# A change to a kernel

A Trainium2 kernel in Tile. Each change is traced through the code before it is run; then its result is given, and at the end why.

## The inputs

From the reference program:

~~~python
D_MODEL = 1024
BATCH = 1
SEQ = 256
DEPTH = 1
HEAD_DIM = 64
RWKV_HEADS = 8
RWKV_WIDTH = RWKV_HEADS * HEAD_DIM
MOBA_HEADS = 8
MOBA_WIDTH = MOBA_HEADS * HEAD_DIM
DECAY_LORA = 64
AAA_LORA = 64
GATE_LORA = 160
MOBA_BLOCK = 256
MOBA_TOPK = 3
Q_CHUNK = 64
ROT_DIM = HEAD_DIM // 4
ROPE_THETA = 500000.0
D_FF = 2816
CONV_WIDTH = 3
NORM_EPS = 1e-6
GN_EPS = 64e-5
N_BRANCH = 2
RWKV_IN = 3 * RWKV_WIDTH + DECAY_LORA + AAA_LORA + GATE_LORA
MOBA_IN = 3 * MOBA_WIDTH
GATE_IN = N_BRANCH * D_MODEL
IN_COLS = RWKV_IN + MOBA_IN + GATE_IN
kernel_name = 'hybrid_rwkv7_moba_convffn_block'
_drawn_inputs = setup_inputs
def setup_inputs(seed: int = 0) -> dict:
    key = jax.random.key(seed)
    ks = iter(jax.random.split(key, 32))
    L = DEPTH
    f32 = jnp.float32
    def nrm(shape, scale):
        return jax.random.normal(next(ks), shape, f32) * scale
    def unif(shape, lo, hi):
        return jax.random.uniform(next(ks), shape, f32, lo, hi)
    x = nrm((BATCH, SEQ, D_MODEL), 1.0)
    positions = jnp.broadcast_to(jnp.arange(SEQ, dtype=jnp.int32), (BATCH, SEQ))
    return {
        'x': x,
        'positions': positions,
        'norm1_g': 1.0 + nrm((L, D_MODEL), 0.02),
        'w_in': nrm((L, D_MODEL, IN_COLS), D_MODEL ** -0.5),
        'rwkv_mu': unif((L, RWKV_IN), 0.0, 1.0),
        'w_decay_up': nrm((L, DECAY_LORA, RWKV_WIDTH), 0.5 * DECAY_LORA ** -0.5),
        'decay_bias': unif((L, RWKV_WIDTH), -6.5, -1.5),
        'w_aaa_up': nrm((L, AAA_LORA, RWKV_WIDTH), 0.5 * AAA_LORA ** -0.5),
        'aaa_bias': nrm((L, RWKV_WIDTH), 0.1),
        'w_gate_up': nrm((L, GATE_LORA, RWKV_WIDTH), GATE_LORA ** -0.5),
        'rwkv_k_k': 0.85 + nrm((L, RWKV_WIDTH), 0.05),
        'rwkv_k_a': 1.0 + nrm((L, RWKV_WIDTH), 0.05),
        'rwkv_r_k': nrm((L, RWKV_HEADS, HEAD_DIM), 0.1),
        'rwkv_ln_g': 1.0 + nrm((L, RWKV_WIDTH), 0.02),
        'rwkv_ln_b': nrm((L, RWKV_WIDTH), 0.02),
        'q_norm_g': 1.0 + nrm((L, HEAD_DIM), 0.02),
        'k_norm_g': 1.0 + nrm((L, HEAD_DIM), 0.02),
        'w_branch_a': nrm((L, RWKV_WIDTH, D_MODEL), RWKV_WIDTH ** -0.5),
        'w_branch_b': nrm((L, MOBA_WIDTH, D_MODEL), MOBA_WIDTH ** -0.5),
        'w_out': nrm((L, D_MODEL, D_MODEL), D_MODEL ** -0.5),
        'norm2_g': 1.0 + nrm((L, D_MODEL), 0.02),
        'w_ffn_up': nrm((L, D_MODEL, 2 * D_FF), D_MODEL ** -0.5),
        'ffn_conv_w': nrm((L, CONV_WIDTH, D_FF), CONV_WIDTH ** -0.5),
        'ffn_conv_b': nrm((L, D_FF), 0.02),
        'w_ffn_down': nrm((L, D_FF, D_MODEL), D_FF ** -0.5),
    }
def setup_inputs(seed=0):
    import zlib
    import numpy as np
    out = dict(_drawn_inputs(seed))
    spreads = {}
    factors = {'norm1_g': 3.945,
     'w_decay_up': 8.0,
     'aaa_bias': 4.131,
     'rwkv_k_k': 30.566,
     'rwkv_k_a': 2.938,
     'rwkv_ln_g': 60.685,
     'rwkv_ln_b': 57.073,
     'q_norm_g': 29.251,
     'k_norm_g': 28.695,
     'norm2_g': 11.317,
     'ffn_conv_b': 16.134}
    for name, (base, spread) in spreads.items():
        noise = np.random.default_rng([zlib.crc32(name.encode()), seed]).standard_normal(out[name].shape)
        drawn = base * np.exp(spread * noise) if base else spread * noise
        out[name] = jnp.asarray(drawn.astype(out[name].dtype))
    for name, factor in factors.items():
        out[name] = (out[name] * factor).astype(out[name].dtype)
    return out
~~~

## The kernel

This version passes the check below. Parts that the changes do not touch are left out, as marked.

~~~python
import math
from contextlib import ExitStack
import numpy as np
import concourse.bass as bass
import concourse.tile as tile
from concourse import mybir
F32 = mybir.dt.float32
F32R = mybir.dt.float32r
I32 = mybir.dt.int32
AF = mybir.ActivationFunctionType
OP = mybir.AluOpType
AX = mybir.AxisListType
PSUM = bass.MemoryType.PSUM
DRAM = bass.MemoryType.DRAM
S = 256
D = 1024
H = 8
N = 64
CW = 512
DFF = 2816
RWKV_IN = 1824
MOBA0 = RWKV_IN
GATE0 = RWKV_IN + 3 * CW
ROT = 16
HALF = 8
NORM_EPS = 1e-6
GN_EPS = 64e-5
GATE_AT = 33
SLACK = {"chain": 1.7, "att": 1.4, "lv1": 2.5, "gn": 2.0}
DEC = math.exp(-0.5)
NEG = -3.0e38
def body(tc, x, positions, norm1_g, w_in, rwkv_mu, w_decay_up, decay_bias, w_aaa_up,
         aaa_bias, w_gate_up, k_k, k_a, r_k, ln_g, ln_b, q_norm_g, k_norm_g, w_branch_a,
         w_branch_b, w_out, norm2_g, w_up, conv_w, conv_b, w_down, out):
    nc = tc.nc
    act, dve, pool, pe = nc.scalar, nc.vector, nc.gpsimd, nc.tensor
    ctx = ExitStack()
    with ctx:
        cst = ctx.enter_context(tc.tile_pool(name="cst", bufs=1))
        wp = ctx.enter_context(tc.tile_pool(name="wp", bufs=1))
        sb = ctx.enter_context(tc.tile_pool(name="sb", bufs=1))
        ps = ctx.enter_context(tc.tile_pool(name="ps", bufs=1, space=PSUM))
        dr = ctx.enter_context(tc.tile_pool(name="dr", bufs=1, space=DRAM))
        joined = [False]
        NB4, NRAW, NHI, NLO = 10, 4, 4, 3
        def b8(name, shape):
            return sb.tile(shape, F32, name=name, tag="b8", bufs=5)
        def b4(name, shape=(128, 4, 256), dt=F32):
            return sb.tile(list(shape), dt, name=name, tag="b4", bufs=NB4)
        def by(name, shape=(128, 4, 256), dt=F32):
            return cst.tile(list(shape), dt, name=name, tag="by", bufs=4)
        def t1(name, shape=(128, 256), dt=F32):
            return sb.tile(list(shape), dt, name=name, tag="c1", bufs=8)
        def b2(name, shape, dt=F32):
            return sb.tile(shape, dt, name=name, tag="b2", bufs=9)
        def acc(name="acc"):
            return ps.tile([128, 512], F32, name=name, tag="acc", bufs=3)
        def chp(name="ch"):
            return ps.tile([128, 512], F32, name=name, tag="ch", bufs=3)
        def atp(name="at"):
            return ps.tile([128, 512], F32, name=name, tag="at", bufs=2)
        xr = x.rearrange("b s d -> (b s) d")
        def load_x():
            xs = []
            for t in range(2):
                xt = b4("x").rearrange("p a b -> p (a b)")
                for cs in (slice(0, 512), slice(512, 1024)):
                    nc.sync.dma_start(xt[:, cs], xr[t * 128:(t + 1) * 128, cs])
                xs.append(xt)
            return xs
        def rows(ap, n):
            return ap.rearrange("o d -> (o d)").rearrange("(n c) -> n c", c=128)
        p0 = t1("p0", (8, 128))
        p1 = t1("p1", (51, 128))
        mu1 = rwkv_mu[0]
        rk1 = r_k[0].rearrange("h n -> (h n)").rearrange("(n c) -> n c", c=128)
        x_sb = load_x()
        early = [b8("early", [128, 2, 1024]) for _ in range(2)]
        AR = b8("AR", [128, 16, 2, 64])
        ones = cst.tile([128, 512], mybir.dt.bfloat16, name="ones")
        idle = acc("idle")
        def keep_warm(n):
            for _ in range(n):
                pe.matmul(idle, ones[:, 0:128], ones, start=True, stop=True)
        jp = t1("jp", (128, 128), I32)
        jl = t1("jl", (128, 2, 64), I32)
        ident = cst.tile([128, 128], F32, name="ident")
        eps1 = cst.tile([128, 2], F32, name="eps1")
        warm = cst.tile([128, 1], F32, name="warm")
        gmask = cst.tile([128, 128], F32, name="gmask")
        bones = cst.tile([128, 128], F32, name="bones")
        bonr = cst.tile([128, 128], F32R, name="bonr")
        rowf = cst.tile([128, 1], F32, name="rowf")
        mhalf = cst.tile([128, 4], F32, name="mhalf")
        m16 = cst.tile([128, 64], F32, name="m16")
        m32 = cst.tile([128, 64], F32, name="m32")
        cmask = cst.tile([128, 128], F32, name="cmask")
        rst = cst.tile([128, 4 * S], mybir.dt.bfloat16, name="rst")
        def late_consts():
            pool.memset(rst, 1.0)
            pool.memset(rst.rearrange("p (c i) -> p c i", i=64)[:, :, 0:1], 0.0)
            pool.memset(mhalf, -0.5)
            pool.memset(bones, 0.0)
            for q in range(2):
# ... lines 105 to 115 left out
                    pool.memset(m32[32 * q:32 * q + 32, 0:32], 1.0)
        def masks():
            dve.tensor_reduce(rowf, ident.rearrange("p (a b c) -> p a b c", a=4, b=2)[:, :, 1, :],
                              axis=AX.XY, op=OP.add)
            dve.tensor_scalar(m16, m16, rowf, None, op0=OP.mult)
        par = cst.tile([128, 59], F32, name="par")
        cpar = cst.tile([128, 88], F32, name="cpar")
        G1, MU, DB, AB, KK_, KA, RK, LG, LB, G2 = 0, 8, 23, 27, 31, 35, 39, 43, 47, 51
        omm = cst.tile([128, 15], F32, name="omm")
        omka = cst.tile([128, 4], F32, name="omka")
        def late_params():
            pt = atp("pt")
            pe.transpose(pt[:, 0:51], p1, ident[:51, :51])
            dve.tensor_copy(par[:, 8:59], pt[:, 0:51])
            dve.tensor_scalar(omm, par[:, MU:MU + 15], -1.0, 1.0, op0=OP.mult, op1=OP.add)
            dve.tensor_scalar(omka, par[:, KA:KA + 4], -1.0, 1.0, op0=OP.mult, op1=OP.add)
        def col(i):
            return par[:, i:i + 1]
        wdu = cst.tile([128, CW], F32, name="wdu")
        cst.tile([128, 848], F32, name="gap")
        gqk = cst.tile([128, 2, 64], F32, name="gqk")
        posi = sb.tile([128, 2], I32, name="posi")
        loads, at_ = [], 0
        for r, n in ((mu1[0:1792].rearrange("(n c) -> n c", c=128), 14),
                     (bass.AP(tensor=mu1.tensor, offset=mu1.offset + 1792, ap=[[32, 1], [0, 4], [1, 32]]), 1),
                     (rows(decay_bias, 4), 4), (rows(aaa_bias, 4), 4), (rows(k_k, 4), 4), (rows(k_a, 4), 4),
                     (rk1, 4), (rows(ln_g, 4), 4), (rows(ln_b, 4), 4), (rows(norm2_g, 8), 8)):
            dst = p1[at_:at_ + n]
            loads.append((dst if at_ != 14 else dst.rearrange("n (r c) -> n r c", c=32), r))
            at_ += n
        loads += [(wdu[0:64], w_decay_up[0]), (wdu[64:128], w_aaa_up[0])]
        for i, g in enumerate((q_norm_g, k_norm_g)):
            loads.append((gqk[:, i], bass.AP(tensor=g.tensor, offset=g.offset, ap=[[0, 128], [1, 64]])))
        loads.append((posi, positions[0].rearrange("(t p) -> p t", p=128)))
        def small_loads(n):
            for _ in range(n):
                nc.gpsimd.dma_start(*loads.pop(0))
        last_exp = []
        trig = cst.tile([128, 2, 2, HALF], F32, name="trig")
        def rope_tables():
            ang = sb.tile([128, 2, 2, HALF], F32, name="ang")
            posf = sb.tile([128, 2], F32, name="posf")
            dve.tensor_copy(posf, posi)
            inv = sb.tile([128, HALF], F32, name="inv")
            fr = (500000.0 ** (-np.arange(HALF) / HALF)).astype(np.float32)
            for i in range(HALF):
                dve.memset(inv[:, i:i + 1], float(fr[i]))
            for t in range(2):
                dve.tensor_scalar(ang[:, 0, t], inv, posf[:, t:t + 1], None, op0=OP.mult)
            turns = sb.tile([128, 2, 2, HALF], F32, name="turns")
            MAGIC = 12582912.0
            dve.tensor_scalar(turns[:, 0], ang[:, 0], 1.0 / (2 * math.pi), None, op0=OP.mult)
            dve.tensor_scalar(turns[:, 1], turns[:, 0], 0.25, None, op0=OP.add)
            dve.tensor_scalar(turns, turns, MAGIC, None, op0=OP.add)
            dve.tensor_scalar(turns, turns, MAGIC, None, op0=OP.subtract)
            c1 = 6.28125
            c2 = float(np.float32(round((2 * math.pi - c1) * 2 ** 20) / 2 ** 20))
            c3 = 2 * math.pi - c1 - c2
            dve.tensor_copy(ang[:, 1], ang[:, 0])
            for c in (c1, c2, c3):
                dve.scalar_tensor_tensor(ang, turns, -c, ang, op0=OP.mult, op1=OP.add)
            dve.tensor_scalar(ang[:, 1], ang[:, 1], math.pi / 2, None, op0=OP.add)
            dve.tensor_scalar(ang, ang, 3.1415925, -3.1415925, op0=OP.min, op1=OP.max)
            with tc.issue_after(last_exp[0]):
                act.activation(trig, ang, AF.Sin)
        queue, raws, halves, ready = [], [], [], []
        nlo = [1]
        def load_next(first=False, into=None):
            if queue:
                ap = queue.pop(0)
                raw = wp.tile([128, 1024], F32, name="raw", tag="raw", bufs=NRAW) if into is None else into
                if ap is None:
                    nc.sync.dma_start(raw[:, 0:CW], w_gate_up[0, 0:128])
                    for r in range(4):
                        nc.sync.dma_start(raw[32 * r:32 * r + 32, CW:2 * CW], w_gate_up[0, 128:160])
                    raws.append((raw, 2, CW))
                    return
                k, c = ap.shape[1], ap.shape[2]
                rv = raw[:, :k * c].rearrange("p (k c) -> p k c", k=k)
                for ks in ((slice(0, 2), slice(2, 4)) if first else (slice(0, k),)):
                    nc.sync.dma_start(rv[:, ks], ap[:, ks])
                raws.append((raw, k, c))
        def spread(t, k, c):
            v = t[:, :k * c]
            if c >= 128:
                return v
            return v.rearrange("p (k c) -> p k c", k=k)[:, :, None, :].to_broadcast([128, k, 128 // c, c])
        def wide(t, k, c):
            v = t[:, :k * max(c, 128)]
            return v if c >= 128 else v.rearrange("p (k r c) -> p k r c", k=k, c=c)
        nhi = [0]
        def split_hi():
            if raws:
                nhi[0] += 1
                eng = dve if nhi[0] in (4, 5, 6) else act
                raw, k, c = raws.pop(0)
                hi = wp.tile([128, 1024], F32R, name="whi", tag="whi", bufs=NHI)
                if eng is act:
                    act.copy(wide(hi, k, c), spread(raw, k, c))
                else:
                    eng.tensor_copy(wide(hi, k, c), spread(raw, k, c))
                halves.append((raw, hi, k, c))
        def split_lo(eng=dve):
            if halves:
                raw, hi, k, c = halves.pop(0)
                n = k * max(c, 128)
                lo = wp.tile([128, 1024], F32R, name="wlo", tag="wlo", bufs=NLO)
                eng.tensor_tensor(wide(lo, k, c), spread(raw, k, c), wide(hi, k, c).bitcast(F32), op=OP.subtract)
                ready.append((hi[:, :n].rearrange("p (k c) -> p k c", k=k),
                              lo[:, :n].rearrange("p (k c) -> p k c", k=k)))
                nlo[0] += 1
                if not NRAW < nlo[0] <= NRAW + 4:
                    load_next()
        taken = [2]
        def weights(n=1):
            w = ready.pop(0)
            taken[0] += 1
            for _ in range(n):
                split_lo()
                split_hi()
            return w
        win = w_in[0].rearrange("(k p) c -> p k c", p=128)
        def run(gen):
            for _ in gen:
                pass
        def wst(o, n, xh, xl):
            nk, k0 = xh.shape[1], 0
            while k0 < nk:
                wh, wl = weights()
                kb = wh.shape[1]
                for m in range(n):
                    om, ms = o[:, m * 256:m * 256 + 256], slice(m * 128, m * 128 + 128)
                    for k in range(kb):
                        pe.matmul(om, wh[:, k, ms], xh[:, k0 + k], start=k0 + k + m == 0, stop=False,
                                  skip_group_check=True)
                        pe.matmul(om, wh[:, k, ms], xl[:, k0 + k], start=False, stop=False,
                                  skip_group_check=True)
                    for k in range(kb):
                        pe.matmul(om, wl[:, k, ms], xh[:, k0 + k], start=False,
                                  stop=k0 + k == nk - 1 and m == n - 1, skip_group_check=True)
                    yield 0.33 * kb, 0
                k0 += kb
        def xst(ps_, xh, xl, ahead=False):
            nk, k0 = xh.shape[1], 0
            kb = 1024 // ps_[0].shape[1]
            while k0 < nk:
                wh, wl = weights({nk - 2 * kb: 2, nk - kb: 0}.get(k0, 1) if ahead else 1)
                kb = wh.shape[1]
                for t in range(2):
                    ts = slice(t * 128, t * 128 + 128)
                    for k in range(kb):
                        K = k0 + k
                        pe.matmul(ps_[t], xh[:, K, ts], wh[:, k], start=K == 0, stop=False)
                        pe.matmul(ps_[t], xl[:, K, ts], wh[:, k], start=False, stop=False)
                    for k in range(kb):
                        K = k0 + k
                        pe.matmul(ps_[t], xh[:, K, ts], wl[:, k], start=False, stop=K == nk - 1)
                    yield 0.65 * kb, 0
                k0 += kb
        wb = [wa_[0].rearrange("(k p) c -> p k c", p=128) for wa_ in (w_branch_a, w_branch_b)]
        wo = w_out[0].rearrange("(k p) c -> p k c", p=128)
        wu = w_up[0].rearrange("(k p) c -> p k c", p=128)
        wd = w_down[0].rearrange("(k p) c -> p k c", p=128)
        def kh(ap, c0, n):
            kb = 1024 // n
            return [ap[:, k:k + kb, c0:c0 + n] for k in range(0, ap.shape[1], kb)]
        queue += kh(win, 1536, 256)
        for c, n in ((512, 256), (768, 256), (0, 256), (256, 256), (MOBA0, CW), (1024, 256), (1280, 256),
                     (MOBA0 + CW, CW), (GATE0 + D, 256), (MOBA0 + 2 * CW, CW), (GATE0 + D + 256, 256),
                     (GATE0 + D + 512, 256), (GATE0 + D + 768, 256)):
            queue += [win[:, k:k + 1, 1792:2336] for k in range(8)] if c == MOBA0 else kh(win, c, n)
        for j in range(4):
            queue += kh(win, GATE0 + 256 * j, 256)
        for br in (1, 0):
            for j in range(4):
                queue += kh(wb[br], 256 * j, 256)
        WCUT = (0, 512, 1024)
        for c0, c1 in zip(WCUT, WCUT[1:]):
            queue += kh(wo, c0, c1 - c0)
        for j in range(11):
            queue += kh(wu, 256 * j, 256) + kh(wu, DFF + 256 * j, 256)
            if j:
                queue += [wd[:, 2 * j - 2:2 * j - 1, :], wd[:, 2 * j - 1:2 * j, :]]
        queue += [wd[:, 20:21, :], wd[:, 21:22, :]]
        queue.insert(GATE_AT, None)
        hx = cst.tile([128, 4144], F32R, name="hx", tag="hx")[:, 48:4144]
        hx = hx.rearrange("p (k a s) -> p k a s", k=8, a=2)
        hh, hl = hx[:, :, 0], hx[:, :, 1]
        def first_steps():
            for i in range(NRAW):
                load_next(i == 0)
            for t in early:
                for i in range(2):
                    load_next(into=t[:, i])
            dve.memset(ones, 1.0)
            dve.memset(eps1[:, 0:1], NORM_EPS)
            dve.memset(eps1[:, 1:2], GN_EPS)
            keep_warm(8)
            nc.scalar.dma_start(p0, rows(norm1_g, 8))
            pool.iota(jp, pattern=[[1, 128]], base=0, channel_multiplier=-1)
            pool.tensor_scalar(ident, jp, 0.0, None, op0=OP.is_equal)
            for q in range(2):
                pool.iota(jl[64 * q:64 * q + 64], pattern=[[0, 2], [1, 64]], base=0, channel_multiplier=-1)
            small_loads(11)
            act.activation(warm, eps1[:, 0:1], AF.Sqrt)
            ss = sb.tile([128, 2, 2], F32, name="ss1")
            rs = sb.tile([128, 2], F32, name="rs1")
            pt = atp("pt")
            pts = [f("xt").rearrange("p (k t c) -> p k t c", k=2, t=2) for f in (acc, acc, chp, chp, chp, atp, atp)]
            def at(k):
                return pts[min(k, 6)][:, k // 7]
            for t in range(2):
                xn = [b2("xn1", [128, 512]) for _ in range(2)]
                for hf in range(2):
                    act.activation(xn[hf], x_sb[t][:, hf * 512:hf * 512 + 512], AF.Square,
                                   accum_out=ss[:, t, hf:hf + 1])
                    if hf == 0:
                        dve.tensor_scalar(ss[:, t, 0:1], ss[:, t, 0:1], 1.0 / D, NORM_EPS,
                                          op0=OP.mult, op1=OP.add)
                act.activation(rs[:, t:t + 1], ss[:, t, 1:2], AF.Sqrt, scale=1.0 / D, bias=ss[:, t, 0:1])
                dve.reciprocal(rs[:, t:t + 1], rs[:, t:t + 1])
                for hf in range(2):
                    src = x_sb[t][:, hf * 512:hf * 512 + 512]
                    if t and hf:
                        act.activation(xn[hf], src, AF.Copy, scale=rs[:, t:t + 1])
                    else:
                        dve.tensor_scalar(xn[hf], src, rs[:, t:t + 1], None, op0=OP.mult)
                if t == 0:
                    pe.transpose(pt[:, 0:8], p0, ident[:8, :8])
                    keep_warm(3)
                    dve.tensor_copy(par[:, 0:8], pt[:, 0:8])
                for k in range(8):
                    pe.transpose(at(k)[:, t], xn[k // 4][:, k % 4 * 128:k % 4 * 128 + 128], ident)
                if t == 0:
                    keep_warm(4)
            def high(k):
                act.activation(hh[:, k], at(k).rearrange("p t c -> p (t c)"), AF.Copy, scale=col(G1 + k))
            def low(k):
                dve.scalar_tensor_tensor(hl[:, k], at(k).rearrange("p t c -> p (t c)"), col(G1 + k),
                                         hh[:, k].bitcast(F32), op0=OP.mult, op1=OP.subtract)
            def tiles(nm):
                return wp.tile([128, 1024], F32R, name=nm, tag=nm, bufs=NHI if nm == "whi" else NLO)
            raw, _, _ = raws.pop(0)
            hi, lo = tiles("whi"), tiles("wlo")
            hs = [slice(i * 512, i * 512 + 512) for i in range(2)]
            dve.tensor_copy(hi[:, hs[0]], raw[:, hs[0]])
            pool.tensor_copy(hi[:, hs[1]], raw[:, hs[1]])
            for k in range(4):
                high(k)
            for i in range(2):
                pool.tensor_tensor(lo[:, hs[i]], raw[:, hs[i]], hi[:, hs[i]].bitcast(F32), op=OP.subtract)
            load_next()
            small_loads(len(loads))
            for k in range(4):
                low(k)
            raw1, k1, c1 = raws.pop(0)
            hi1 = tiles("whi")
            act.copy(hi1[:, hs[0]], raw1[:, hs[0]])
            dve.tensor_copy(hi1[:, hs[1]], raw1[:, hs[1]])
            halves.append((raw1, hi1, k1, c1))
            nhi[0] += 1
            for k in range(4, 8):
                high(k)
                low(k)
            split_lo()
            split_hi()
            split_lo()
            split_hi()
            p = acc()
            ws = [(hi.rearrange("p (k c) -> p k c", k=4), lo.rearrange("p (k c) -> p k c", k=4)), ready.pop(0)]
            def first(K, lo_, xx):
                w = ws[K // 4][lo_]
                for m in range(2):
                    pe.matmul(p[:, m * 256:m * 256 + 256], w[:, K % 4, m * 128:m * 128 + 128], xx[:, K],
                              start=not lo_ and K + m == 0 and xx is hh, stop=bool(lo_) and K == 7 and m == 1,
                              skip_group_check=True)
            def both(k0, k1):
                for K in range(k0, k1):
                    first(K, 0, hh)
                    first(K, 0, hl)
            both(0, 4)
            first(0, 1, hh)
            first(1, 1, hh)
            both(4, 6)
            first(2, 1, hh)
            first(3, 1, hh)
            both(6, 8)
            for K in range(4, 8):
                first(K, 1, hh)
            late_params()
            act.activation(warm, eps1[:, 0:1], AF.Sigmoid)
            late_consts()
            return p
        E = mybir.EngineType
        with tc.manual_schedule(engines={E.PE, E.Activation, E.DVE, E.Pool}):
            p = first_steps()
        def shift(dst, p, i):
            act.activation(dst, p, AF.Copy, scale=omm[:, i:i + 1])
            dve.scalar_tensor_tensor(dst[:, 1:S], p[:, 0:S - 1], col(MU + i), dst[:, 1:S],
                                     op0=OP.mult, op1=OP.add)
        def proj2():
            p = acc()
            yield from wst(p, 2, hh, hl)
            return p
        def now(gen):
            while True:
                try:
                    next(gen)
                except StopIteration as e:
                    return e.value
        xwa = t1("xwa")
        xg = b2("xg", [128, 2, S])
        shift(xwa, p[:, 0:256], 12)
        act.activation(xwa[0:64], xwa[0:64], AF.Tanh)
        shift(xg[:, 0], p[:, 256:512], 13)
        def flat(t):
            return t.rearrange("p a b -> p (a b)")
        def ch16(t):
            return t.rearrange("p a (c i) -> p (a c) i", i=64)
        def ch4(t):
            return t.rearrange("p a (c i) -> p a c i", i=64)
        def bsl(q):
            return slice(64 * (1 - q), 64 * (1 - q) + 64)
        def half(q):
            return slice(64 * q, 64 * q + 64)
        zs = {}
        done = {}
        xgs = []
        between = []
        yah = []
        PAR = ((0, half(0)), (1, half(1)))
        QA = ((0, 0), (1, 1), (0, 1), (1, 0))
        def gslot(ct, c=0):
            return 8 * (ct % 2) + 4 * (ct // 2) + c
        def proj4(nm, i0):
            z = b4("z" + nm)
            for j in range(2):
                p = yield from proj2()
                for i in range(2):
                    shift(z[:, 2 * j + i], p[:, i * 256:(i + 1) * 256], i0 + 2 * j + i)
                while between:
                    between.pop()()
            zs[nm] = z
        def need(nm, d):
            while nm not in d:
                yield 0, 0.5
        def settle(p):
            for q, hs in PAR:
                pe.matmul(p[hs, 256:320], ident[hs, hs], ident[hs, hs], start=True, stop=True)
        def chain():
# ... lines 466 to 479 left out
            L = by("L")
            dve.tensor_tensor_scan(flat(L), rst, flat(sg), 0.0, op0=OP.mult, op1=OP.add)
            e2, e3 = sg, L
            act.activation(flat(e2), flat(L), AF.Exp, scale=-DEC)
            last_exp.append(act.activation(flat(e3), flat(L), AF.Exp, scale=DEC).ins)
            for ct in range(4):
                act.activation(kp[:, ct], av[:, ct], AF.Identity, scale=col(KA + ct),
                               bias=omka[:, ct:ct + 1])
            PC = cst.tile([128, 4, 4], F32, name="PC")
# ... lines 489 to 493 left out
            for ct in range(4):
                act.activation(sq[:, ct], zk[:, ct], AF.Square, scale=col(KK_ + ct))
            yield 0, 4.5
            p = [chp("pss") for _ in range(2)]
# ... lines 498 to 526 left out
            KB = cst.tile([128, 2112], F32, name="KB", tag="KB")
            def kbv(q, a):
                return KB[:, 64 * q:64 * q + 2048].rearrange("p (u a i) -> p u a i", a=2, i=64)[:, :, a]
            def kb(q, u):
                return KB[half(q), 128 * u + 64 * q:128 * u + 64 * q + 128]
            dve.scalar_tensor_tensor(AR[:, :, 0, 1:64], ch16(kk)[:, :, 1:64], -1.0,
                                     ch16(e2)[:, :, 0:63], op0=OP.mult, op1=OP.mult)
            act.activation(AR[:, :, 0, 0], ch16(kk)[:, :, 0], AF.Copy, scale=-1.0)
            yield 0, 2.0
            bb = av
# ... lines 537 to 546 left out
            G = [b8(f"G{q}", [128, 16, 128]) for q in range(2)]
            d1 = dr.tile([128, 256], F32, name="d1")
            d2 = dr.tile([8, 2, 16, 256], F32, name="d2")
            Tb = sb.tile([128, 16, 16], F32, name="Tb")
            def banks(nm):
                return [[(chp if j else atp)(nm) for _ in range(2)] for j in range(2)]
# ... lines 553 to 580 left out
            with tc.issue_after(last_g):
# ... lines 582 to 584 left out
                act.copy(flat(bph), flat(bp))
                dve.tensor_tensor(flat(bpl), flat(bp), flat(bph).bitcast(F32), op=OP.subtract)
                act.copy(xgh[:, 0], xg[:, 0])
                dve.tensor_tensor(xgl, xg[:, 0], xgh[:, 0].bitcast(F32), op=OP.subtract)
            xgs.append(xgh)
            for q, hs in PAR:
                for b in range(4):
# ... lines 592 to 599 left out
            tmp = sb.tile([128, 64], F32, name="tmp")
# ... lines 601 to 609 left out
            X = b8("X", [128, 2, 16, 64])
            pool.memset(X, 0.0)
            def to_x(eng, side, x, us_, src):
                b = src[1]
                q0 = bsl(side).start + 16 * b
                eng.dma_start(X[q0:q0 + 16, x, us_, 16 * b:16 * b + 16],
                              d2[4 * src[0] + b, x, src[2]].rearrange("u (i n) -> i u n", i=16))
            for q in range(2):
                for b in range(4):
                    to_x(nc.sync, q, 0, slice(0, 16), (q, b, slice(0, 16)))
            for q in range(2):
                for b in range(4):
                    for a in range(2):
                        to_x((nc.sync, nc.gpsimd)[a], a, 1, slice(8 * q, 8 * q + 8), (q, b, slice(8 * a, 8 * a + 8)))
            yield from need("v", zs)
            zv = zs["v"]
            VU = b8("VU", [128, 4, 2, 4, 64])
# ... lines 627 to 647 left out
            def bank(nm):
                return chp(nm).rearrange("p (u n) -> p u n", u=8)
            def level(side, w, v):
                return v.rearrange("p u (b c) -> p u b c", c=2 * w)[:, :, :, side * w:side * w + w]
            def half_bank(nm, w, pool_=chp):
                return pool_(nm)[:, 0:256].rearrange("p (u b c) -> p u b c", u=8, c=w)
            def zeros():
                P = [b2("P", [128, 8, 64]) for _ in range(2)]
                for t in P:
                    pool.memset(t, 0.0)
                return P
            def below(w):
                p = [half_bank("pp", w) for _ in range(2)]
                for i in range(8):
                    for q, a in QA:
                        u = 8 * a + i
                        pe.matmul(p[q][bsl(a), i], G[q][bsl(q), u, 0:64], level(0, w, X[bsl(q), 0, u:u + 1])[:, 0],
                                  start=True, stop=True)
                return p
            def masked(P, p, mk, w):
                m = level(0, w, mk[:, None, :])
                dve.tensor_tensor(level(0, w, P), p, m.to_broadcast([128, 8, 32 // w, w]), op=OP.mult)
            def added(side, g, p, w):
                v = level(side, w, X[:, side, 8 * g:8 * g + 8])
                dve.tensor_tensor(v, v, p, op=OP.add)
            def plain(P, w):
                p = [half_bank("px", w) for _ in range(2)]
                for i in range(8):
                    for q, a in QA:
                        pe.matmul(p[a][bsl(q), i], X[bsl(a), 1, 8 * q + i], level(0, w, P[q][bsl(a), i:i + 1])[:, 0],
                                  start=True, stop=True)
                return p
            def turned_(q, P, w):
                p = [half_bank("px", w, f) for f in (chp, acc)]
                for i in range(8):
                    for a in range(2):
                        u = 8 * q + i
                        pe.matmul(p[i % 2][bsl(a ^ i % 2), i // 2], P[bsl(a), i],
                                  level(1, w, X[bsl(a), 1, u:u + 1])[:, 0], start=True, stop=True)
                return p
            def crossed(q, p, w):
                v = level(1, w, X[:, 1, 8 * q:8 * q + 8:2])
                dve.tensor_tensor(v, v, p[0][:, 0:4], op=OP.add)
                for a in range(2):
                    v = level(1, w, X[bsl(a), 1, 8 * q + 1:8 * q + 8:2])
                    dve.tensor_tensor(v, v, p[1][bsl(1 - a), 0:4], op=OP.add)
# ... lines 694 to 700 left out
            for j in range(2):
# ... lines 702 to 714 left out
                for i in range(2):
                    ct = 2 * j + i
                    pgi = pg[:, i * 256:i * 256 + 256]
                    act.activation(A1[:, ct], pgi, AF.Copy, scale=col(LG + ct))
                    dve.scalar_tensor_tensor(bon[:, ct], bon[:, ct], col(LB + ct), pgi,
                                             op0=OP.add, op1=OP.mult)
            A2 = bon
            yield 0, 2.8
            P = zeros()
# ... lines 724 to 747 left out
            def group_norm():
                for c in range(4):
# ... lines 750 to 752 left out
                    st = sb.tile([128, 3, 4], F32, name="st", tag="st", bufs=2)
# ... lines 754 to 759 left out
                    dve.tensor_reduce(st[:, 1], sq2, axis=AX.X, op=OP.add)
                    marks.append(dve.tensor_scalar(st[:, 1], st[:, 1], N * GN_EPS, None, op0=OP.add))
                    pool.tensor_tensor(st[:, 2], st[:, 1], mhalf, op=OP.pow)
                    yield 0, 1.6
# ... lines 764 to 778 left out
                    act.copy(yah_[:, :, cs], yf)
                    dve.tensor_tensor(yal[:, :, cs], yf, yah_[:, :, cs].bitcast(F32), op=OP.subtract)
                    yield 0.5, 2.0
            threads.insert(1, ["gn", group_norm(), 0.0])
            joined[0] = True
            St = None
            for c in range(4):
                pb_ = [chp("pb").rearrange("p (b a n) -> p b a n", b=4, a=2) for _ in range(2)]
                pz, pu, py = ([p[:, b] for p in pb_] for b in range(3))
                if St is not None:
                    for j in range(2):
                        for q, a in QA:
# ... lines 791 to 798 left out
                    for q in range(2):
                        zadd = dve.tensor_tensor(Z0[:, q, c], pz[q], Z0[:, q, c], op=OP.add)
                    zadds.append(zadd)
                    yield 0.8, 2.0
                for j in range(2):
                    for q, a in QA:
                        pe.matmul(pu[a][bsl(q), j], X[bsl(a), 1, 8 * q + 4 * j + c], Z0[bsl(a), q, c, j],
                                  start=St is None and j == 0, stop=False, skip_group_check=True)
                for a in range(2):
                    act.copy(VU[bsl(0), c, 0, a:4:2], pu[a][bsl(0)])
                    dve.tensor_copy(VU[bsl(1), c, 1, a:4:2], pu[a][bsl(1)])
                yield 0.6, 2.3
                if c < 3:
# ... lines 812 to 817 left out
                    pcb = PC[:, :, c][:, :, None].to_broadcast([128, 4, 64])
                    if St is None:
                        firsts.append(dve.tensor_tensor(Sn, pS[:, 0:4], pcb, op=OP.mult))
                    else:
                        dve.tensor_tensor(Sn, pS[:, 0:4], St, op=OP.add)
# ... lines 823 to 839 left out
        def finish_qk(ps_, i, t):
# ... lines 841 to 848 left out
            r2 = sb.tile([128, 8], F32, name="r2", tag="r2", bufs=2)
            dve.tensor_reduce(r2, s2.rearrange("p (h n) -> p h n", h=8), axis=AX.X, op=OP.add)
            act.activation(r2, r2, AF.Sqrt, scale=1.0 / N, bias=eps1[:, 0:1])
            dve.reciprocal(r2, r2)
            nh = 8 // len(ps_)
# ... lines 854 to 858 left out
            ro = sb.tile([128, 4, 8, HALF], F32, name="ro", tag="ro", bufs=2)
# ... lines 860 to 865 left out
            dve.tensor_tensor(ro[:, 3], y1, sn, op=OP.mult)
            dve.tensor_tensor(y1, ro[:, 0], ro[:, 1], op=OP.subtract)
            dve.tensor_tensor(y2, ro[:, 2], ro[:, 3], op=OP.add)
        def flat3(t):
            return t.rearrange("p h n -> p (h n)")
        def attention():
            qkT = []
            for i in range(2):
# ... lines 874 to 882 left out
                yield (0.6, 4.2) if i == 0 else (0.6, 1.0)
                qkT.append(dT)
            qT, kT = qkT
            sc0 = by("sc", (128, 8, 128))
            sc1 = cst.tile([128, 2112], F32, name="sc1", tag="KB")[:, 0:2048].rearrange("p (h k) -> p h k", k=256)
# ... lines 888 to 902 left out
            def softmax(t, j, nh, sc):
                nk = 128 * (t + 1)
                mx = sb.tile([128, nh], F32, name="mx", tag="mx", bufs=2)
                most = dve.tensor_reduce(mx, sc, axis=AX.X, op=OP.max)
                dve.tensor_scalar(mx, mx, -0.125, None, op0=OP.mult)
                sm = sb.tile([128, nh], F32, name="sm", tag="sm", bufs=3)
                for h in range(nh):
                    act.activation(sc[:, h], sc[:, h], AF.Exp, scale=0.125, bias=mx[:, h:h + 1],
                                   accum_out=sm[:, h:h + 1])
                sums.append(sm)
                return most
            def normed(i, behind, also):
                t, j, nh, sc = parts[i]
                with tc.issue_after(behind.ins), tc.issue_after(also.ins):
                    dve.reciprocal(sums[i], sums[i])
                    dve.tensor_tensor(sc, sc, sums[i][:, :, None].to_broadcast([128, nh, 128 * (t + 1)]), op=OP.mult)
            def turned_w(t, j, nh, sc):
                pTs = [b2("pT", [128, 512]) for _ in range(2)]
                pp = [atp("ppt").rearrange("p (g i c) -> p g i c", g=2, i=4) for _ in range(2)]
                for g in range(2):
                    for i in range(4):
                        h, b = g * nh // 2 + i // (t + 1), i % (t + 1)
                        for q, hs in PAR:
                            pe.transpose(pp[q][:, g, i], sc[hs, h, b * 128:b * 128 + 128], ident[hs, hs])
                for g in range(2):
                    for q in range(2):
                        act.copy(pTs[g].rearrange("p (i q c) -> p i q c", i=4, q=2)[:, :, q], pp[q][:, g])
                return pTs
            def weighted(t, pTs):
                po = (atp if t else acc)("po").rearrange("p (i c) -> p i c", i=4)
                for ct in range(4):
                    for b in range(t + 1):
                        for q, hs in PAR:
                            n = (2 * ct + q) * (t + 1) + b
                            pe.matmul(po[hs, ct], qkv[2][:, b, 2 * ct + q],
                                      pTs[n // 4][:, n % 4 * 128:n % 4 * 128 + 128],
                                      start=ct + b == 0, stop=ct == 3 and b == t, skip_group_check=True)
                hv = ybh[:, :, t * 128:t * 128 + 128]
                act.copy(hv, po)
                dve.tensor_tensor(ybl[:, :, t * 128:t * 128 + 128], po, hv.bitcast(F32), op=OP.subtract)
            for i, part in enumerate(parts):
                scores(*part)
# ... lines 945 to 966 left out
        def gates(br, j):
            if j % 2 == 0:
                gt2 = b4("gt", (128, 2, 512))
                gts[br][j:j + 2] = gt2[:, 0], gt2[:, 1]
            p = yield from proj2()
            tanhs.append(act.activation(gts[br][j], p, AF.Tanh, scale=0.5).ins)
        mhl = []
        def branch(br, yh, yl):
            for j in range(4):
# ... lines 976 to 979 left out
                if br == 0:
                    mh, ml = mhl
                    dve.tensor_tensor(gt, gt, gts[1][j], op=OP.add)
                    hv = mh[:, 2 * j:2 * j + 2].rearrange("p a c -> p (a c)")
                    act.activation(hv, gt, AF.Copy, scale=0.5)
                    dve.scalar_tensor_tensor(ml[:, 2 * j:2 * j + 2].rearrange("p a c -> p (a c)"),
                                             gt, 0.5, hv.bitcast(F32), op0=OP.mult, op1=OP.subtract)
        def bulk():
            yield from proj4("k", 4)
            yield from proj4("r", 0)
            def attention_input(i):
                qkv.append(b4("qkv", (128, 2, 8, 64)))
                ps_ = [acc(), acc()]
                yield from xst(ps_, hh, hl)
                for t in range(2):
                    finish_qk([ps_[t]], i, t)
            def queries():
                qkv.append(b4("qkv", (128, 2, 8, 64)))
                pa, pb = [acc(), acc()], chp("pq")
                for k in range(8):
# ... lines 1000 to 1011 left out
                def turn():
                    p = chp("pxg")
                    for t in range(2):
                        pe.transpose(p[:, t * 128:t * 128 + 128], xt[:, t].rearrange("p a c -> p (a c)"), ident)
                    shift(xg[:, 1], p[:, 0:256], 14)
                between.append(turn)
                for t in range(2):
                    finish_qk([pa[t][:, 32:288], pb[:, t * 256:t * 256 + 256]], 0, t)
            def gate_input():
                while not xgs:
                    yield 0, 0.5
                xgh = xgs[0]
                with tc.issue_after(tanhs[0]):
                    act.activation(xg[:, 1], xg[:, 1], AF.Tanh, scale=0.5)
                act.activation(xgh[:, 1], xg[:, 1], AF.Copy, scale=0.5, bias=0.5)
                dve.tensor_scalar(xg[:, 1], xg[:, 1], 0.5, 0.5, op0=OP.mult, op1=OP.add)
                for r in (32, 96):
                    ws = slice(r, r + 32)
                    dve.tensor_tensor(xgh[ws, 1], xg[ws, 1], xgh[ws, 1].bitcast(F32), op=OP.subtract)
            while not last_exp:
                yield 0, 0.5
# ... lines 1033 to 1049 left out
        while threads:
            th = next((h for h in threads if h[2] <= now_t), None)
            if th is None:
                th = min(threads, key=lambda h: h[2])
                now_t = th[2]
# ... lines 1055 to 1064 left out
        p2 = t1("p2", (88, 128))
        nc.gpsimd.dma_start(p2[0:66], conv_w[0].rearrange("w (n c) -> (w n) c", c=128))
        nc.gpsimd.dma_start(p2[66:88], rows(conv_b, 22))
        mhl += [sb.tile([128, 8, S], F32R, name=n, tag="b8", bufs=5) for n in ("mh", "ml")]
        run(branch(0, *yah))
        mh, ml = mhl
        hx = cst.tile([128, 4144], F32R, name="hx", tag="hx")[:, 0:4096]
# ... lines 1072 to 1074 left out
        ss = sb.tile([128, 2, 2], F32, name="ss2")
        rs = sb.tile([128, 2], F32, name="rs2")
        rsb = t1("rsb")
        def turned(k0, k1):
            for k in range(k0, k1, 2):
                p = (chp if k < 6 else atp)("xt").rearrange("p (k t c) -> p k t c", k=2, t=2)
                for t in range(2):
                    for i in range(2):
                        pe.transpose(p[:, i, t], x_sb[t][:, (k + i) * 128:(k + i) * 128 + 128], ident)
                for i in range(2):
                    pk = p[:, i].rearrange("p t c -> p (t c)")
                    a = act.activation(hh[:, k + i], pk, AF.Copy, scale=col(G2 + k + i)).ins
                    d = dve.scalar_tensor_tensor(hl[:, k + i], pk, col(G2 + k + i), hh[:, k + i].bitcast(F32),
                                                 op0=OP.mult, op1=OP.subtract).ins
                pool.tensor_copy(h2[k // 4][:, k % 4:k % 4 + 2], hh[:, k:k + 2].bitcast(F32))
            return a, d
        for i, (c0, c1) in enumerate(zip(WCUT, WCUT[1:])):
            cs = slice(c0, c1)
            ps_ = [acc()[:, 0:c1 - c0] for _ in range(2)]
            run(xst(ps_, mh, ml, c1 == D))
            for t in range(2):
                dve.tensor_tensor(x_sb[t][:, cs], x_sb[t][:, cs], ps_[t], op=OP.add)
            mid = turned(c0 // 128, c1 // 128)
            with tc.issue_after(mid[0]):
                for t in range(2):
                    junk = b2("junk", [128, 512])
                    act.activation(junk[:, 0:c1 - c0], x_sb[t][:, cs], AF.Square, accum_out=ss[:, t, i:i + 1])
        def token_scale():
            rx = t1("rx2", (128, 2, 128))
            p = chp("prs")
            for t in range(2):
                dve.tensor_reduce(rs[:, t:t + 1], ss[:, t], axis=AX.X, op=OP.add)
            act.activation(rs, rs, AF.Sqrt, scale=1.0 / D, bias=eps1[:, 0:1])
            dve.reciprocal(rs, rs)
            dve.tensor_copy(rx, rs[:, :, None].to_broadcast([128, 2, 128]))
# ... lines 1110 to 1128 left out
        def summed(dst, p):
            dve.tensor_reduce(dst, p.rearrange("p (a s) -> p s a", a=2), axis=AX.X, op=OP.add)
# ... lines 1131 to 1145 left out
        for j in range(11):
# ... lines 1147 to 1159 left out
            for m in range(2):
                n = 2 * j + m
                pm = an[:, m]
                cv = t1("cv")
                act.activation(cv, pm, AF.Identity, scale=cpar[:, 44 + n:45 + n],
                               bias=cpar[:, 66 + n:67 + n])
                dve.scalar_tensor_tensor(cv[:, 1:S], pm[:, 0:S - 1], cpar[:, 22 + n:23 + n], cv[:, 1:S],
# ... lines 1167 to 1169 left out
                act.activation(cv, cv, AF.Gelu)
                cvs.append(cv)
            pb = up(atp)
            for m in range(2):
# ... lines 1174 to 1177 left out
                act.copy(hb[:, 0, m], cv)
                dve.tensor_tensor(hb[:, 1, m], cv, hb[:, 0, m].bitcast(F32), op=OP.subtract)
            prev.append((j, hb))
            if len(prev) == 2:
                down(*prev.pop(0))
        of = out.rearrange("b s d -> (b s) d")
        j, hb = prev.pop(0)
        ws = [weights(), weights()]
        pre, last = t1("pre"), acc()[:, 0:256]
# ... lines 1187 to 1205 left out
_INS = ['x', 'positions', 'norm1_g', 'w_in', 'rwkv_mu', 'w_decay_up', 'decay_bias', 'w_aaa_up',
# ... lines 1207 to 1209 left out
def kernel(**inputs):
# ... lines 1211 to 1214 left out
    for name in _INS:
        a = np.ascontiguousarray(inputs[name])
        arrays[f"in_{name}_dram"] = a
        args.append(nc.dram_tensor(f"in_{name}_dram", a.shape, mybir.dt.from_np(a.dtype),
                                   kind="ExternalInput").ap())
    args.append(nc.dram_tensor("out_0_dram", (1, S, D), F32, kind="ExternalOutput").ap())
    with tile.TileContext(nc) as tc:
# ... lines 1222 to 1225 left out
~~~

## The check

Each version is built for the chip and then run in the instruction-level simulator with its race detector on. The run must end, and the outputs must be finite and agree with the reference within bounds. A version can fail by a data race, a semaphore race, a deadlock, NaN or inf, wrong values, a read of memory that it has not written, or a refusal by the build. The simulator fills memory that was never written with NaN and refuses most reads of bytes that still belong to an earlier tile. Tile gives a tile its slot at its first write; tiles of one tag take their slots in the order in which the code first writes them, while other ready work may be reordered; a deadlock over slots is found when the kernel is built.

## Change 1, to the kernel above

~~~diff
--- before.py
+++ after.py
@@ -26,6 +26,7 @@
 NORM_EPS = 1e-6
 GN_EPS = 64e-5
 GATE_AT = 33
+DMA_LO = {20, 23, 26, 29, 32}
 SLACK = {"chain": 1.7, "att": 1.4, "lv1": 2.5, "gn": 2.0}
 DEC = math.exp(-0.5)
 NEG = -3.0e38
@@ -188,13 +189,13 @@
                     nc.sync.dma_start(raw[:, 0:CW], w_gate_up[0, 0:128])
                     for r in range(4):
                         nc.sync.dma_start(raw[32 * r:32 * r + 32, CW:2 * CW], w_gate_up[0, 128:160])
-                    raws.append((raw, 2, CW))
+                    raws.append((raw, 2, CW, None))
                     return
                 k, c = ap.shape[1], ap.shape[2]
                 rv = raw[:, :k * c].rearrange("p (k c) -> p k c", k=k)
                 for ks in ((slice(0, 2), slice(2, 4)) if first else (slice(0, k),)):
                     nc.sync.dma_start(rv[:, ks], ap[:, ks])
-                raws.append((raw, k, c))
+                raws.append((raw, k, c, ap))
         def spread(t, k, c):
             v = t[:, :k * c]
             if c >= 128:
@@ -208,19 +209,25 @@
             if raws:
                 nhi[0] += 1
                 eng = dve if nhi[0] in (4, 5, 6) else act
-                raw, k, c = raws.pop(0)
+                raw, k, c, ap = raws.pop(0)
                 hi = wp.tile([128, 1024], F32R, name="whi", tag="whi", bufs=NHI)
                 if eng is act:
                     act.copy(wide(hi, k, c), spread(raw, k, c))
                 else:
                     eng.tensor_copy(wide(hi, k, c), spread(raw, k, c))
-                halves.append((raw, hi, k, c))
+                lo = None
+                if nhi[0] + 1 in DMA_LO:
+                    lo = wp.tile([128, 1024], F32R, name="wlo", tag="wlo", bufs=NLO)
+                    act.activation(lo, raw, AF.Copy, scale=-1.0)
+                    nc.gpsimd.dma_start(lo[:, :k * c].rearrange("p (k c) -> p k c", k=k), ap, accum_op=OP.add)
+                halves.append((raw, hi, lo, k, c))
         def split_lo(eng=dve):
             if halves:
-                raw, hi, k, c = halves.pop(0)
+                raw, hi, lo, k, c = halves.pop(0)
                 n = k * max(c, 128)
-                lo = wp.tile([128, 1024], F32R, name="wlo", tag="wlo", bufs=NLO)
-                eng.tensor_tensor(wide(lo, k, c), spread(raw, k, c), wide(hi, k, c).bitcast(F32), op=OP.subtract)
+                if lo is None:
+                    lo = wp.tile([128, 1024], F32R, name="wlo", tag="wlo", bufs=NLO)
+                    eng.tensor_tensor(wide(lo, k, c), spread(raw, k, c), wide(hi, k, c).bitcast(F32), op=OP.subtract)
                 ready.append((hi[:, :n].rearrange("p (k c) -> p k c", k=k),
                               lo[:, :n].rearrange("p (k c) -> p k c", k=k)))
                 nlo[0] += 1
@@ -355,7 +362,7 @@
                                          hh[:, k].bitcast(F32), op0=OP.mult, op1=OP.subtract)
             def tiles(nm):
                 return wp.tile([128, 1024], F32R, name=nm, tag=nm, bufs=NHI if nm == "whi" else NLO)
-            raw, _, _ = raws.pop(0)
+            raw, _, _, _ = raws.pop(0)
             hi, lo = tiles("whi"), tiles("wlo")
             hs = [slice(i * 512, i * 512 + 512) for i in range(2)]
             dve.tensor_copy(hi[:, hs[0]], raw[:, hs[0]])
@@ -368,11 +375,11 @@
             small_loads(len(loads))
             for k in range(4):
                 low(k)
-            raw1, k1, c1 = raws.pop(0)
+            raw1, k1, c1, _ = raws.pop(0)
             hi1 = tiles("whi")
             act.copy(hi1[:, hs[0]], raw1[:, hs[0]])
             dve.tensor_copy(hi1[:, hs[1]], raw1[:, hs[1]])
-            halves.append((raw1, hi1, k1, c1))
+            halves.append((raw1, hi1, None, k1, c1))
             nhi[0] += 1
             for k in range(4, 8):
                 high(k)
~~~

### Trace

**1. The diff, hunk by hunk.**
- `DMA_LO = {20, 23, 26, 29, 32}`: new constant, compared with `nhi[0] + 1`.
- `load_next`: tuples in `raws` gain a fourth field, `None` for `w_gate_up`, else the DRAM view `ap`.
- `split_hi`: for selected blocks it takes a `wlo` tile (F32R, [128, 1024], bufs 3), writes it with `act.activation(lo, raw, AF.Copy, scale=-1.0)`, then issues a GpSimd DMA from `ap` into `lo` with `accum_op=OP.add`. `halves` gains `lo`.
- `split_lo`: allocation and `tensor_tensor` subtract run only `if lo is None`.
- `first_steps`: unpackings widened, `None` added to the `halves` tuple.

No PSUM bank or explicit semaphore is touched.

**2. Tuple widths.** Both appends to `raws` have four fields and all three printed pops unpack four. Both appends to `halves` have five fields and `split_lo` unpacks five. Consistent.

**3. Which blocks are selected?** Block 0 is popped in `first_steps` with no count. Block 1 is popped there with `nhi[0] += 1`, giving 1. Each `split_hi` increments before popping, so `nhi[0]` is the 0-based queue index. `nhi[0] + 1 in DMA_LO` selects indices 19, 22, 25, 28, 31.

Queue by index, with `kb = 1024 // n`:
- 0-1: column 1536; 2-9: columns 512, 768, 0, 256 (two each, k=4, c=256).
- 10-17: the eight `win[:, k:k + 1, 1792:2336]`, k=1, c=544.
- 18-19: column 1024; 20-21: column 1280.
- 22-25: `MOBA0 + CW` = 2336, n=512, k=2.
- 26-27: `GATE0 + D`, n=256.
- 28-31: `MOBA0 + 2 * CW` = 2848, k=2, c=512.
- 32: `GATE0 + D + 256`; 33: `None` from `queue.insert(GATE_AT, None)`.

So 19 is K-rows 4-7 of the RWKV v columns 1024:1280. 22 and 25 are the first and last blocks of the MoBA keys. 28 and 31 are the first and last of the MoBA values.

**4. Can `ap` be `None`, or can `raw` be partly unwritten?** The activation reads all 1024 columns of `raw`. The load writes `raw[:, :k * c]`. Index 19 gives 4·256 = 1024, and 22, 25, 28, 31 give 2·512 = 1024. The 544-column blocks end at 17, and `None` sits at 33, where `nhi[0] + 1` = 34 is outside the set. Every byte read was loaded, and the DMA destination [128, k, c] matches `ap`.

**5. Legality of the new operands.** ScalarE writing an F32R SBUF tile from an F32 SBUF tile has the operand types of `act.copy(wide(hi, k, c), spread(raw, k, c))` four lines above, and Copy with an immediate scale is an ordinary activation. The DMA goes from F32 DRAM to F32R SBUF and accumulates. The Trainium skill, "DMA: Bandwidth & Descriptors", states that a float32r destination always counts as a cast, and that both cast and accumulate are available only from GpSimd. The DMA is issued by `nc.gpsimd`, so the engine is the right one for each. Whether the builder accepts cast and accumulate together, the Trainium skill does not say. The descriptor load is 128 partitions × k runs of 1 or 2 KiB, which is small. This question stays open as a build risk.

**6. Ordering on `lo`.** The same page warns that an accumulating DMA reads its destination and writes it later, so any concurrent write is lost. The accesses here are the ScalarE write, the DMA read-modify-write, then `pe.matmul(om, wl[:, k, ms], ...)` or `wl[:, k]` in `xst`. All three name the same tile, so Tile's dependency tracking places semaphores between them, and indices 19 and up lie outside the `manual_schedule` block, which splits only indices up to 3. The neighbour on ScalarE is the `hi` copy, which reads the same `raw` and writes another tile. The removed subtract was the last reader of `raw`. Its slot is now released after the two ScalarE reads, and `load_next()` in `split_lo` still waits on that release. No unordered pair appears.

**7. Slots of `wlo` (3).** After `first_steps`, `ready` holds block 2 and `halves` holds block 3. `weights()` popping block i then runs `split_lo` (i+1) and `split_hi` (i+2).
- Pop 17: lo18 by DVE, then hi19 and the early lo19. Live: lo17, lo18, lo19, three slots. lo19 needs lo16 released, and its matmuls are earlier in the code.
- Pop 18: no allocation for 19, hi20 only.
- Pop 20: lo21, early lo22; live 20, 21, 22.
- Pop 29, last case: lo30, early lo31; live 29, 30, 31.

First writes stay in index order, and the selected indices are three apart, so two early tiles never coincide. The bodies of `queries` and `bulk` are partly left out, including how block 17 is consumed. On the printed lines three slots suffice.

**8. The value in `lo`.** The old line gives `lo = raw − hi`, the part of w lost when `hi` is rounded to F32R. The new lines write `−raw` and add `ap`, which is the same w. `hi` is never read. Does that still yield the residual? It depends on the conversion at the activation's output.
- The tile is F32R, so the write converts exactly as the `hi` copy does. With r the sign-symmetric rounding, the stored value is r(−w) = −r(w) = −hi.
- The DMA adds w, giving w − hi, then any cast to F32R on that sum, matching the old subtract's F32R output.
- If F32R writes do not round, hi = w, the old lo is 0 and the new lo is −w + w = 0.

Both cases reproduce the old value. How float32r rounds, the Trainium skill does not say.

**9. One variant breaks the equality.** If the DMA casts the source to F32R before adding, lo = r(w) − r(w) = 0 and the residual term vanishes for five blocks. The error is then finite, of the size of the F32R rounding on half the K range of v columns 1024:1280, of the keys and of the values. The keys matter most: gains near 29 on q and k give logits in the hundreds after the 0.125 scale, so small key errors shift softmax weights. The order of cast and add is not shown anywhere, so this is a possibility only.

**10. Space.** No new tag and no larger tile: `wlo` keeps shape and bufs. The sum is skipped.

**11. Weighing.** No fault is certain on the printed lines. The possible ones, in the order met: a build refusal of the accumulating, casting DMA (step 5), then lost residuals (step 9). The riskiest new access is `nc.gpsimd.dma_start(lo..., ap, accum_op=OP.add)`. It is closed by the preceding `act.activation(lo, raw, AF.Copy, scale=-1.0)`, which writes all 1024 columns of the F32R tile first and supplies −hi. The forecast is a pass, with refusal at build the leading alternative.

Verdict before the run: it passes the check (chance of passing: 60 in 100).

### Result

The version passed the check. It also gave the right result on a Trainium2 chip.

## Why change 1 passed

A near version read memory that it had not written, or went out of bounds:

~~~text
RuntimeError: Attempt to read data for sbuf tensor raw_356 (id: 64) accessed memory that's potentially conflicting with
  - raw_115 (line 187, 
~~~

From that version to this one:

~~~diff
--- before.py
+++ after.py
@@ -27,5 +27,5 @@
 GN_EPS = 64e-5
 GATE_AT = 33
-DMA_LO = {12, 15, 18}
+DMA_LO = {20, 23, 26, 29, 32}
 SLACK = {"chain": 1.7, "att": 1.4, "lv1": 2.5, "gn": 2.0}
 DEC = math.exp(-0.5)
~~~

The weakest new line is `act.activation(lo, raw, AF.Copy, scale=-1.0)`. It reads all 1024 columns of `raw`, while `load_next` writes only `raw[:, :k * c]`. The older readers in `split_hi` and `split_lo` go through `spread`, which slices `t[:, :k * c]`; this one does not. Only the contents of `DMA_LO` keep it in bounds.

`nhi[0] + 1 in DMA_LO` selects queue indices one below the constants. `{20, 23, 26, 29, 32}` gives 19 (4·256 = 1024) and 22, 25, 28, 31 (2·512 = 1024), so each load fills the whole tile before the read.

The near version's `{12, 15, 18}` gives 11, 14, 17. All lie among indices 10 to 17, the blocks `win[:, k:k + 1, 1792:2336]`, with k·c = 544. Columns 544 to 1023 of the reused `raw` slot, 480 columns, still belong to an earlier tile. The message states the rule: a read of `raw_356` conflicting with `raw_115` is refused. The reader is likely the activation for index 11, the first selected; the message does not name it. That version on a chip: not run.

For values, `lo` holds the negated weight before the GpSimd DMA adds `ap`, and the chip run gave the right result.

The trace in hindsight. Step 4 decided it, on step 3's queue count, which recounts correctly. One false count: step 5's "four lines above"; the `act.copy` stands six lines above the activation. Step 11 named the DMA as riskiest, whereas the near run broke at the full-width read of `raw`.

The result settles step 5 (the build accepts the accumulating DMA into F32R), step 7 (three `wlo` slots suffice) and step 9 (the error stays within bounds). It does not show whether the cast precedes the add. Step 7 rested partly on the left-out bodies of `queries` and `bulk`; step 8 rested on an assumed sign-symmetric float32r rounding.

To carry over. When a change adds an unsliced read of a pooled staging tile that its load fills only to `k * c`, map each selected index to its queue entry and check that `k * c` equals the tile's full width.
